# A change to a kernel

A Trainium2 kernel in raw Bass. Each change is traced through the code before it is run; then its result is given, and at the end why.

## The inputs

From the reference program:

~~~python
D_MODEL = 1024
BATCH = 1
SEQ = 2048
DEPTH = 2
A_EXPAND = 2
A_WIDTH = A_EXPAND * D_MODEL
A_GROUPS = 8
A_GROUP_DIM = A_WIDTH // A_GROUPS
CHUNK = 128
HEAD_DIM = 64
Q_HEADS = D_MODEL // HEAD_DIM
KV_HEADS = 2
Q_PER_KV = Q_HEADS // KV_HEADS
WINDOW = 128
ROPE_THETA = 10000.0
EPS = 1e-6
kernel_name = "yoco_gmlp_swa_sink_hybrid"
_drawn_inputs = setup_inputs
def setup_inputs(seed: int = 0) -> dict:
    key = jax.random.key(seed)
    ks = jax.random.split(key, 24)
    na = DEPTH // 2
    nb = DEPTH - na
    D = D_MODEL
    f32 = jnp.float32
    nrm = lambda k, shape, s: jax.random.normal(k, shape, f32) * s
    x = nrm(ks[0], (BATCH, SEQ, D), 1.0)
    c = nrm(ks[1], (BATCH, D), 1.0)
    positions = jnp.broadcast_to(jnp.arange(SEQ, dtype=jnp.int32)[None, :], (BATCH, SEQ))
    return {
        "x": x,
        "c": c,
        "positions": positions,
        "a_norm": 1.0 + nrm(ks[2], (na, D), 0.02),
        "a_ada_w": nrm(ks[3], (na, D, 3 * D), 0.5 * D ** -0.5),
        "a_ada_b": nrm(ks[4], (na, 3 * D), 0.01),
        "a_w_in": nrm(ks[5], (na, D, 3 * A_WIDTH), D ** -0.5),
        "a_ln_g": 1.0 + nrm(ks[6], (na, A_WIDTH), 0.02),
        "a_ln_b": nrm(ks[7], (na, A_WIDTH), 0.02),
        "a_w_s": nrm(ks[8], (na, A_GROUPS, CHUNK, CHUNK), CHUNK ** -0.5),
        "a_b_s": 1.0 + nrm(ks[9], (na, A_GROUPS, CHUNK), 0.02),
        "a_w_out": nrm(ks[10], (na, A_WIDTH, D), A_WIDTH ** -0.5),
        "kv_norm": 1.0 + nrm(ks[11], (D,), 0.02),
        "w_kv": nrm(ks[12], (D, 2 * KV_HEADS * HEAD_DIM), D ** -0.5),
        "b_norm": 1.0 + nrm(ks[13], (nb, D), 0.02),
        "b_ada_w": nrm(ks[14], (nb, D, 3 * D), 0.5 * D ** -0.5),
        "b_ada_b": nrm(ks[15], (nb, 3 * D), 0.01),
        "b_w_in": nrm(ks[16], (nb, D, 2 * Q_HEADS * HEAD_DIM), D ** -0.5),
        "b_sinks": nrm(ks[17], (nb, Q_HEADS), 0.5),
        "b_w_out": nrm(ks[18], (nb, Q_HEADS * HEAD_DIM, D), (Q_HEADS * HEAD_DIM) ** -0.5),
        "final_norm": 1.0 + nrm(ks[19], (D,), 0.02),
    }
def setup_inputs(seed=0):
    import zlib
    import numpy as np
    out = dict(_drawn_inputs(seed))
    spreads = {}
    factors = {'a_norm': 8.0,
     'a_ada_b': 8.0,
     'a_ln_g': 25.585,
     'a_ln_b': 24.779,
     'a_b_s': 8.0,
     'kv_norm': 25.763,
     'b_norm': 25.378,
     'b_ada_b': 8.0,
     'b_sinks': 64.0,
     'final_norm': 7.924}
    for name, (base, spread) in spreads.items():
        noise = np.random.default_rng([zlib.crc32(name.encode()), seed]).standard_normal(out[name].shape)
        drawn = base * np.exp(spread * noise) if base else spread * noise
        out[name] = __import__('jax').numpy.asarray(drawn.astype(out[name].dtype))
    for name, factor in factors.items():
        out[name] = (out[name] * factor).astype(out[name].dtype)
    return out
~~~

## The kernel

This version passes the check below. Parts that the changes do not touch are left out, as marked.

~~~python
import concourse.bass as bass
from concourse import mybir
from contextlib import ExitStack
F32 = mybir.dt.float32
F32R = mybir.dt.float32r
I32 = mybir.dt.int32
U32 = mybir.dt.uint32
ALU = mybir.AluOpType
ACT = mybir.ActivationFunctionType
AXIS_X = mybir.AxisListType.X
P = 128
D = 1024
SEQ = 2048
WIDTH = 2 * D
KT = D // P
T = 512
NG = SEQ // T
NC = T // P
# ... lines 19 to 39 left out
FACTORS = [("B", 0, 0), ("T", 2), ("T", 3), ("B", 1, 0), ("T", 0), ("B", 1, 1), ("T", 1)]
# ... lines 41 to 85 left out
    for ku in range(2):
# ... lines 87 to 93 left out
SPLIT_HERE = {u: n for n, u in enumerate(w for w in range(FIRST_B) if not kept_split(w))}
REST_VECTOR = {u: n for n, u in enumerate(w for w in SPLIT_HERE if rest_by_vector(w))}
REST_POOL = {u: n for n, u in enumerate(w for w in SPLIT_HERE if not rest_by_vector(w))}
def pieces_in(u):
    return 4 if of_blocks(u) else 8
# ... lines 99 to 103 left out
def b_slots():
    edges = [32, 120, 211, 312, B_PIECES - 26, B_PIECES]
    slots, first = [], 0
    for edge, count in zip(edges, [PRO_SLOTS] + [STEPS] * NG + [TAIL_SLOTS]):
# ... lines 108 to 110 left out
        first = edge
# ... lines 112 to 119 left out
    taken, before, last, turn = [], [], {}, [0, 1]
# ... lines 121 to 133 left out
        last[b] = u
    return taken, before
BUFFER, BEFORE = buffers()
# ... lines 137 to 141 left out
    kind, g, n, ku = B_UNITS[u - FIRST_B]
# ... lines 143 to 157 left out
COMBS = [(0, 1, "a", 0, 0), (0, 2, "a", 1, 1), (0, 3, "a", 2, 0), (0, 4, "a", 3, 1), (0, 4, "v", 0, 2),
# ... lines 159 to 182 left out
    return sum(1 for s, (g, _) in enumerate(SPLIT_STAGES) if g <= i and SPLIT_SLOT[s] == m)
# ... lines 184 to 188 left out
    kind, g, n, ku = B_UNITS[u - FIRST_B]
# ... lines 190 to 193 left out
    kind, g, n, ku, k = unit_of(pc)
# ... lines 195 to 213 left out
ROW_C, ROW_AN, ROW_AB, ROW_KVN, ROW_BN, ROW_LNG, ROW_LNB, ROW_BB = 0, 8, 16, 32, 40, 48, 64, 80
ROWS, FIRST_ROWS = 96, 32
ADA_RING = 7
# ... lines 217 to 222 left out
def yoco_kernel(nc, x, c, positions, a_norm, a_ada_w, a_ada_b, a_w_in, a_ln_g, a_ln_b, a_w_s, a_b_s,
# ... lines 224 to 226 left out
    with ctx:
# ... lines 228 to 231 left out
        K = 1024
# ... lines 233 to 245 left out
        whi = [place(f"w_hi{p}", w_at, [4, 512], F32R) for p, w_at in enumerate(whis_at)]
        wlo = [place(f"w_lo{p}", w_at, [4, 512], F32R) for p, w_at in enumerate(raws_at)]
# ... lines 248 to 254 left out
        adw = place("adw", y_at, [ADA_RING, D], F32)
# ... lines 256 to 261 left out
        hfw = place("hfw", y_at + 16 * K, [KT, T], F32)
# ... lines 263 to 301 left out
        hfx = place("hfx", hfx_at, [2, T], F32)
# ... lines 303 to 324 left out
        stats = place("stats", region(NC * 4 * 6 * 4), [NC, 4, 6], F32)
# ... lines 326 to 332 left out
        sc = small("sc", KT)
        sct = small("sct", KT)
        ga, sa, gb, sb_ = small("ga", KT), small("sa", KT), small("gb", KT), small("sb", KT)
        lngh, lnbh = small("lngh", FT), small("lnbh", FT)
        mv = place("mv", region(32), [NC, 2], F32)
        v_rs, v_nm, v_tmp = small("v_rs", NC), small("v_nm", NC), small("v_tmp", NC)
        ssq, x_rs, x_tmp = small("ssq", NC), small("x_rs", NC), small("x_tmp", NC)
        ssq1, r1, r1t = small("ssq1", NC), small("r1", NC), small("r1t", NC)
        ssq2, r2, r2t, r2u = small("ssq2", 2 * NC), small("r2", NC), small("r2t", NC), small("r2u", NC)
# ... lines 342 to 344 left out
        mhalf = small("mhalf", NC)
# ... lines 346 to 348 left out
        ps = ctx.enter_context(nc.psum_tensor("ps", [P, 4096], F32))
        def bank(b, n=512, at=0):
            return ps[:, 512 * b + at:512 * b + at + n]
        tables = nc.dram_tensor("rope_tables", [NG, P, 2, T], F32).ap()
        x1d = nc.dram_tensor("x1_kept", [NG - 1, P, NC, D], F32).ap()
# ... lines 354 to 360 left out
        def sem(name, per_group=0):
            s = ctx.enter_context(nc.semaphore(name))
            per[name] = per_group
            return s
        def at(name, i, k):
            return per[name] * i + k
# ... lines 367 to 369 left out
        ada_in = [sem(f"ada_in{n}") for n in range(ADA_RING)]
# ... lines 371 to 373 left out
        xk_in, hb_in = [sem(f"xk_in{n}", 16) for n in range(3)], [sem(f"hb_in{n}", 16) for n in range(4)]
        xr_in, hb0_in = sem("xr_in", 16), sem("hb0_in")
        split_in, split_out = [sem(f"split_in{n}") for n in range(2)], [sem(f"split_out{n}") for n in range(2)]
        comb_in, comb_out = [sem(f"comb_in{n}") for n in range(4)], [sem(f"comb_out{n}") for n in range(4)]
        sw_in = [sem(f"sw_in{n}") for n in range(2)]
        oz_in, oz_out = [sem(f"oz_in{n}", 16) for n in range(2)], [sem(f"oz_out{n}") for n in range(2)]
# ... lines 380 to 385 stand in the diff
        kt_full = sem("kt_full", 1)
        s_full, pt_full, pv_full = sem("s_full"), sem("pt_full"), sem("pv_full")
        w_hi, split_hi = sem("w_hi"), sem("split_hi")
        act_pro = sem("act_pro")
        x_sq, h_hi = sem("x_sq", 1), sem("h_hi", 8)
        v_gelu, u_gelu, z_tanh, y_hi = sem("v_gelu", 16), sem("u_gelu", 16), sem("z_tanh", 16), sem("y_hi", 16)
# ... lines 392 to 400 left out
        w_lo, split_lo, comb_lo = sem("w_lo"), sem("split_lo"), sem("comb_lo")
# ... lines 402 to 405 left out
        dve_pro, ada_used, split_gated = sem("dve_pro"), sem("ada_used"), sem("split_gated")
        h_lo = sem("h_lo", 8)
# ... lines 408 to 420 left out
        tab_ready, ga_done, rs_done = sem("tab_ready"), sem("ga_done"), sem("rs_done")
# ... lines 422 to 453 left out
        ROW_SOURCES = (((ROW_C, c), (ROW_AN, a_norm), (ROW_AB, a_ada_b[:, 0:2 * D])),
                       ((ROW_LNG, a_ln_g), (ROW_LNB, a_ln_b), (ROW_BN, b_norm), (ROW_BB, b_ada_b[:, 0:2 * D]),
                        (ROW_KVN, kv_norm.rearrange("(o n) -> o n", o=1))))
        def load_rows(eng, k):
            for at_row, src in ROW_SOURCES[k]:
                n, first = src.shape[1] // P, at_row - FIRST_ROWS * k
                eng.dma_start(rows[k][first:first + n, :], src.rearrange("o (r q) -> (o r) q", q=P)) \
# ... lines 461 to 489 left out
        def _(sp):
# ... lines 491 to 495 left out
            def a_half(u, hh):
# ... lines 497 to 514 left out
                elif product_of(u) is not None:
                    sv, m = product_of(u)
                    _, rows_half, cols_half = FACTORS[m]
# ... lines 518 to 553 left out
            def load_comb(c):
                _, _, whose, n, m = COMBS[c]
                if comb_before(c):
                    sp.wait_ge(comb_out[m], comb_out_before(c))
                elif m == 0:
                    sp.wait_ge(xt_full, 8)
                elif m >= 2:
                    sp.wait_ge(ada_used, 6 * KT)
# ... lines 562 to 566 left out
            def keep_comb(c):
                _, _, whose, n, m = COMBS[c]
# ... lines 569 to 579 left out
            def a_stage(i, q):
                first = uz_unit(i, 0, 0) - 8
# ... lines 582 to 601 left out
                if s is not None:
                    if i == 0:
                        sp.wait_ge(ada_used, 6 * KT)
                    load_split(s)
            def unit(u):
                if BUFFER[u] == 2:
                    sp.wait_ge(y_done, at("y_done", group_of(u) - (product_of(u) is not None), 8))
                elif BUFFER[u] == 3:
                    i = group_of(u)
                    sp.wait_ge(piece_done, PIECES_BY[uz_unit(i, 0, 0)])
                    sp.wait_ge(comb_out[0], combs_out(0, 0))
                for hh in range(2):
                    if BEFORE[u] is not None:
                        sp.wait_ge(piece_done, pieces(BEFORE[u], freed(BEFORE[u], hh)))
                    if u < FIRST_B:
                        a_half(u, hh)
                    else:
                        b_half(u, hh)
            def load_x(n):
                if n >= 1:
                    sp.wait_ge(xt_full, at("xt_full", n - 1, 8))
                    sp.wait_ge(v_gelu, at("v_gelu", n - 1, 16))
                    sp.wait_ge(comb_out[0], combs_out(0, 0))
                    sp.wait_ge(piece_done, pieces(ao_block(n - 1, 1, 0), 4))
                sp.dma_start(xs[:], x[0, T * n:T * n + T, :].rearrange("(c p) d -> p c d", p=P)).then_inc(x_in, 16)
            def load_residual(i):
                if i == NG - 1:
                    sp.wait_ge(xt_full, at("xt_full", i, 8))
                    sp.wait_ge(v_gelu, at("v_gelu", i, 16))
                    sp.wait_ge(piece_done, pieces(ao_block(i, 1, 0), 4))
# ... lines 632 to 636 left out
            def load_ada(n):
                piece, kt = n // KT, n % KT
                if n >= ADA_RING:
                    sp.wait_ge(ada_used, n - ADA_RING + 1)
                w = (a_ada_w if piece < 3 else b_ada_w)[0]
                sp.dma_start(adw[:, n % ADA_RING, :], w[P * kt:P * kt + P, D * (piece % 3):D * (piece % 3) + D]) \
                    .then_inc(ada_in[n % ADA_RING], 16)
            def keep_turned(i, kt):
                m, _ = stage_of(i, kt)
# ... lines 646 to 653 left out
            def load_xk(g, part):
                first, n = ((0, 4), (4, 2), (6, 2))[part]
# ... lines 656 to 668 left out
            for i in range(NG):
# ... lines 670 to 685 left out
                for n in range(2, 16):
# ... lines 687 to 697 left out
                    if i == NG - 1 and n == 14:
                        sp.wait_ge(piece_done, pieces(ao_block(i, 5, 1), 4))
# ... lines 700 to 713 left out
            for s, slot in enumerate(SLOTS):
# ... lines 715 to 722 left out
                for k, pc in enumerate(slot):
                    u = FIRST_B + pc // 8
                    for hh in range(2):
                        if freed(u, hh) == pc % 8 + 1 and u + 2 < UNITS:
                            sp.wait_ge(piece_done, pieces(u, freed(u, hh)))
                            b_half(u + 2, hh)
                    kind, ug, n, ku, q = unit_of(pc)
                    if kind == "qz" and n == 3 and q == 7 and ug >= 1:
                        sp.wait_ge(piece_done, b_pieces(pc + 1))
                        load_oz(ug - 1, ku)
                    if kind == "qz" and n == 3 and ug == 0 and (q == 7 or (ku == 1 and q == 3)):
                        sp.wait_ge(piece_done, b_pieces(pc + 1))
                        load_xk(1, ku if q == 7 and ku == 0 else 1 if q == 3 else 2)
                    if kind == "b" and n == 1 and ug < NG - 2 and (q == 7 or (ku == 1 and q == 3)):
                        sp.wait_ge(piece_done, b_pieces(pc + 1))
                        load_xk(ug + 2, ku if q == 7 and ku == 0 else 1 if q == 3 else 2)
                    if kind == "kv" and q % 2 == 1 and (ug >= 1 or q >= 4):
                        sp.wait_ge(piece_done, b_pieces(pc + 1))
# ... lines 741 to 773 left out
        def _(pool):
# ... lines 775 to 802 left out
            g.tensor_tensor(freq[:], freq[:], sign[:], ALU.mult).then_inc(pool_pro, 1)
            def lo(u, halves=(0, 1)):
# ... lines 805 to 807 left out
                for hh in halves:
                    rows_ = slice(2 * hh, 2 * hh + 2)
                    pool.wait_ge(w_hi, 2 * SPLIT_HERE[u] + hh + 1)
                    g.tensor_tensor(wlo[p][:, rows_], raw[p][:, rows_], whi[p][:, rows_].bitcast(F32),
                                    ALU.subtract).then_inc(w_lo, 1)
# ... lines 813 to 847 left out
            def rstd(dst_, src, tmp, signal):
# ... lines 849 to 851 left out
                g.tensor_tensor(dst_, tmp, mhalf[:, 0:tmp.shape[1]], ALU.pow).then_inc(signal, 1)
# ... lines 853 to 865 left out
            for i in range(NG):
# ... lines 867 to 871 left out
                else:
                    pool.wait_ge(piece_done, PIECES_BY[FIRST[i]])
                    pool.wait_ge(xt_full, at("xt_full", i, 8))
                    s_sums(0)
                    pool.wait_ge(h_hi, at("h_hi", i, 8))
# ... lines 877 to 911 left out
                if i == NG - 1:
                    pool.wait_ge(piece_done, PIECES_BY[FIRST_B])
# ... lines 914 to 935 left out
            def tasks(pc):
# ... lines 937 to 942 left out
                if chunk is not None:
# ... lines 944 to 947 left out
                    g.tensor_scalar(r2u[:, k:k + 1], ssq2[:, NC + k:NC + k + 1], 1.0 / D, r2t[:, k:k + 1],
                                    ALU.mult, ALU.add)
# ... lines 950 to 962 left out
        def _(act):
# ... lines 964 to 968 left out
            def hi(u, halves=(0, 1)):
                if kept_split(u):
                    return
                p = BUFFER[u]
                for hh in halves:
                    rows_ = slice(2 * hh, 2 * hh + 2)
                    act.wait_ge(raw_in[2 * p + hh], landed(u))
                    s_.activation(whi[p][:, rows_], raw[p][:, rows_], ACT.Copy).then_inc(w_hi, 1)
# ... lines 977 to 996 left out
            def s_round(i, s, halves=(0, 1)):
                for q in halves:
                    act.wait_ge(s_sum, s_summed(i, s, q))
                    tiles = slice(2 * q, 2 * q + 2)
# ... lines 1001 to 1006 left out
            def x_squares(n):
                for cnk in range(NC):
# ... lines 1009 to 1015 left out
            def x1_squares(n):
# ... lines 1017 to 1020 left out
                for k, cnk in enumerate((2, 3, 0, 1) if n == NG - 1 else range(NC)):
                    if n == NG - 1:
                        act.wait_ge(ao_read, at("ao_read", n, 5 + k))
                    last = squares(x1_of(n)[:, cnk, :], ssq1[:, cnk:cnk + 1],
                                   junk[1][:] if n < NG - 1 else x1[:, cnk, :])
                last.then_inc(x1_sq, 1)
# ... lines 1027 to 1035 stand in the diff
                m, before = stage_of(i, kt)
                act.wait_ge(t1_full, at("t1_full", i, kt + 1))
                if before:
                    act.wait_ge(xk_out[m], 16 * before)
                    act.wait_ge(hb_out[m], 16 * before)
                s_.activation(xks[m][:, 0, :], bank(b), ACT.Copy, scale=vec[:, ROW_KVN + kt:ROW_KVN + kt + 1])
                s_.activation(hbs[m][:, 0, :], bank(b), ACT.Identity, bias=sb_[:, kt:kt + 1], scale=gb[:, kt:kt + 1]) \
                    .then_inc(t1_hi, 1)
            def v_chunk(j, cnk):
                return vy[:, 2048 * j:2048 * j + 2048].rearrange("p (g c n) -> p g c n", g=2, c=NC)[:, :, cnk, :]
            def x_scale(n):
                act.wait_ge(x_rstd, at("x_rstd", n, 1))
                act.drain()
                for cnk in range(NC):
# ... lines 1050 to 1054 left out
            act.wait_ge(ga_done, 1)
# ... lines 1056 to 1066 left out
            for i in range(NG):
                if i == 0:
                    for j in range(4):
                        hi(v_unit(0, 2 * j + 2))
                        for cnk in range(NC):
                            act.wait_ge(piece_done, pieces(v_unit(0, 2 * j + 1), 2 * cnk + 2))
# ... lines 1073 to 1084 left out
                def v_blocks(sv):
                    for c in range(2):
                        act.wait_ge(piece_done, pieces(v_unit(i, 7 * sv), 3 + c))
# ... lines 1088 to 1114 left out
                def factor_round(m, q):
                    if m >= 2:
                        act.wait_ge(piece_done, pieces(ao_block(i, m - 2, q), 4))
# ... lines 1118 to 1126 left out
                def out_keep(m):
                    for c in range(2):
                        act.wait_ge(piece_done, pieces(ao_block(i, m, 1), 3 + c))
# ... lines 1130 to 1141 left out
                for g in range(GROUPS):
# ... lines 1143 to 1155 left out
                    for ft in range(2):
                        act.wait_ge(piece_done, pieces(uz_unit(i, g, 1), 2 * ft + 2))
                        s_.activation(gu[:, ft, :], bank(ft), ACT.Gelu_apprx_tanh).then_inc(u_gelu, 1)
                    for ft in range(2):
                        act.wait_ge(piece_done, pieces(uz_unit(i, g, 1), 2 * ft + 6))
# ... lines 1161 to 1211 left out
            def oz_round(a):
                g, hg = a // STEPS, a % STEPS // 4
                for m in range(2):
# ... lines 1215 to 1222 left out
                    else:
                        there = oz_tile(g, n)
                        if n >= 4:
                            act.wait_ge(piece_done, b_pieces(8 * B_AT[("b", g - 1, 1, 0)] + 8))
# ... lines 1227 to 1231 left out
            def tasks(pc):
                kind, g, n, ku, k = unit_of(pc)
                if kind == "kv" and k == 7:
                    if g >= 1:
                        act.wait_ge(vf_shifted, g)
                    for cnk in range(NC):
                        if cnk < 3:
                            act.wait_ge(kv_full, at("kv_full", g, cnk + 1))
                        else:
                            act.wait_ge(piece_done, b_pieces(pc + 1))
                        s_.activation(kvf[:, cnk + 1, :], bank(cnk, 2 * P), ACT.Copy).then_inc(kv_copied, 1)
                tile = gate_at(pc)
                if tile is not None:
                    g1, m = tile
                    act.wait_ge(piece_done, b_pieces(pc + 1))
# ... lines 1247 to 1253 left out
                if tile is not None:
# ... lines 1255 to 1261 left out
                    whole = wh[(8 * g2 + m) % 3]
                    s_.activation(qs[0:64, 2 * m, :], whole[0:64, :], ACT.Copy, scale=SCALE)
                    s_.activation(qs[64:P, 2 * m + 1, :], whole[64:P, :], ACT.Copy, scale=SCALE).then_inc(q_hi, 1)
                kind, q, n, k = column_at(pc - 1)
                if kind == "b":
                    act.wait_ge(bo_read, at("bo_read", q, 4 * n + k + 1))
                    squares(xr_of(q, k)[:, 512 * n:512 * n + 512], ssq2[:, NC * n + k:NC * n + k + 1], junk_b[:]) \
# ... lines 1269 to 1272 left out
            def kv_round(g, kh):
                rows_, cols_ = slice(64 * kh, 64 * kh + 64), slice(P + HEAD * kh, P + HEAD * kh + HEAD)
# ... lines 1275 to 1278 left out
            def kv_double(g, kh):
                here_, there = slice(64 * kh, 64 * kh + 64), slice(64 - 64 * kh, 128 - 64 * kh)
# ... lines 1281 to 1329 left out
        def _(dve):
            v = nc.vector
            def cols(row, n):
                return vec[:, row:row + n]
# ... lines 1334 to 1336 left out
            v.scalar_tensor_tensor(sct[:], sct[:], 1.0, cols(ROW_C, KT), ALU.add, ALU.mult)
            dve.drain()
            v.tensor_scalar(sc[:], sct[:], 0.5, None, ALU.mult)
            dve.wait_ge(rows_full, 1)
            v.tensor_copy(vec[:, FIRST_ROWS:ROWS], bank(2, ROWS - FIRST_ROWS))
            dve.drain()
            v.tensor_scalar(lngh[:], cols(ROW_LNG, FT), 0.5, None, ALU.mult)
# ... lines 1344 to 1350 stand in the diff
                    dve.wait_ge(ada_in[n % ADA_RING], 16 * (n // ADA_RING + 1))
                    if kt == 0:
                        if piece == 2:
                            dve.wait_ge(ada_mm, 1)
                        elif piece >= 4:
                            dve.wait_ge(ada_mm, piece - 1)
                        v.tensor_scalar(there, rows_, sc[:, 0:1], None, ALU.mult).then_inc(ada_used, 1)
                    else:
                        v.scalar_tensor_tensor(there, rows_, sc[:, kt:kt + 1], there,
                                               ALU.mult, ALU.add).then_inc(ada_used, 1)
            def ada_columns(shift, scale, row_bias, row_norm, g_dst, s_dst, signal=None):
                v.tensor_tensor(s_dst, shift, cols(row_bias, KT), ALU.add)
                v.tensor_tensor(g_dst, scale, cols(row_bias + KT, KT), ALU.add)
                dve.drain()
                last = v.scalar_tensor_tensor(g_dst, g_dst, 1.0, cols(row_norm, KT), ALU.add, ALU.mult)
                if signal is not None:
                    last.then_inc(signal, 1)
                dve.drain()
            def x1_scale(n):
                for cnk in range(NC):
                    if cnk == 0:
                        if n < NG - 1:
                            dve.wait_ge(x1_out, at("x1_out", n, 64))
                        dve.wait_ge(x1_rstd, at("x1_rstd", n, 1))
                    last = v.tensor_scalar(x1[:, cnk, :], x1_of(n)[:, cnk, :], r1[:, cnk:cnk + 1], None, ALU.mult)
# ... lines 1376 to 1389 stand in the diff
                turn = (0.25, 0.0)[m]
                dve.drain()
                if m == 0:
                    dve.wait_ge(pool_pro, 3)
                    if j >= 1:
                        dve.wait_ge(tab_out, 16 * j)
                    dve.wait_ge(pos_in, at("pos_in", j, 16))
                    v.tensor_scalar(tabi[:].bitcast(F32), tabi[:], freq[:], None, ALU.mult)
                    dve.drain()
                angle, out_ = tabi[:].bitcast(F32), tabo[:, m, :]
                v.tensor_scalar(tabs[:], angle, 1.0 / TWO_PI, turn, ALU.mult, ALU.add)
                dve.drain()
                v.tensor_scalar(out_, tabs[:], MAGIC, None, ALU.add)
                dve.drain()
                v.tensor_scalar(tabs[:], out_, -MAGIC, None, ALU.add)
                dve.drain()
                v.scalar_tensor_tensor(out_, tabs[:], -C1, angle, ALU.mult, ALU.add)
                dve.drain()
                v.scalar_tensor_tensor(out_, tabs[:], -C2, out_, ALU.mult, ALU.add)
                dve.drain()
                v.scalar_tensor_tensor(out_, tabs[:], -C3, out_, ALU.mult, ALU.add)
                dve.drain()
                v.tensor_scalar(out_, out_, turn * TWO_PI, PI_BELOW, ALU.add, ALU.min)
# ... lines 1413 to 1416 left out
            def turned_rest(i, kt, b):
                m, _ = stage_of(i, kt)
                dve.wait_ge(t1_hi, at("t1_hi", i, kt + 1))
                v.scalar_tensor_tensor(xks[m][:, 1, :], bank(b), vec[:, ROW_KVN + kt:ROW_KVN + kt + 1],
                                       xks[m][:, 0, :].bitcast(F32), ALU.mult, ALU.subtract)
                dve.drain()
                v.tensor_scalar(bank(b), bank(b), gb[:, kt:kt + 1], sb_[:, kt:kt + 1], ALU.mult, ALU.add)
# ... lines 1424 to 1426 left out
            def gate_split(i, q):
# ... lines 1428 to 1433 left out
                v.tensor_tensor(wsr[m][:], wsr[m][:], gate_b[:, None, 512 * n:512 * n + 512].broadcast_to([P, 2, T]),
                                ALU.mult).then_inc(split_gated, 1)
            def take_up(i, n, cnk, there):
                half = slice(512 * n, 512 * n + 512)
                dve.drain()
                v.tensor_tensor(there, there, gate_a[:, half], ALU.mult)
                dve.drain()
                v.tensor_tensor(x1_of(i)[:, cnk, half], x1_of(i)[:, cnk, half], there, ALU.add) \
                    .then_inc(ao_read, 1)
            def out_there(i, m, c):
                dve.wait_ge(piece_done, pieces(ao_block(i, m, 1), 3 + c))
                return bank(OUT_BANK[m] + c)
            def out_add(i, m, c, there, base):
                product = out_there(i, m, c)
                dve.drain()
                v.tensor_tensor(there[:, c, :], base[:, c, :], product, ALU.add).then_inc(out_sum, 1)
            def out_done(i, m, c, base, n, cnk):
                product = out_there(i, m, c)
                dve.drain()
                v.tensor_tensor(product, base[:, c, :], product, ALU.add)
# ... lines 1454 to 1478 left out
            for i in range(NG):
# ... lines 1480 to 1485 left out
                def block_out(sv, m, *outs):
                    b = (0 if m % 2 == sv else 2)
                    for c in range(2):
                        dve.wait_ge(piece_done, pieces(v_unit(i, 7 * sv + m), 3 + c))
# ... lines 1490 to 1530 left out
                if i == 0:
# ... lines 1532 to 1542 left out
                    v.tensor_tensor(gate_a[:], gate_a[:], ps[:, 3072:4096], ALU.add).then_inc(dve_pro, 1)
# ... lines 1544 to 1559 left out
                    v.tensor_tensor(gate_b[:], gate_b[:], ps[:, 2048:3072], ALU.add).then_inc(dve_pro, 1)
# ... lines 1561 to 1571 left out
                v.scalar_tensor_tensor(v_nm[:], mv[:, :, 0], -1.0, v_rs[:], ALU.mult, ALU.mult).then_inc(v_shift, 1)
# ... lines 1573 to 1577 left out
                def uz_group(g):
# ... lines 1579 to 1588 left out
                    for ft in range(2):
                        dve.wait_ge(mix_full, at("mix_full", i, 2 * g + ft + 1))
                        v.scalar_tensor_tensor(gu[:, ft, :].rearrange("p (c t) -> p c t", c=NC),
# ... lines 1592 to 1594 left out
                                               ALU.mult, ALU.add).then_inc(mix_used, 1)
                    dve.drain()
                    v.tensor_tensor(vy[:, 1024 * g:1024 * g + 1024].rearrange("p (f t) -> p f t", f=2),
                                    wz[:], gu[:], ALU.mult).then_inc(y_done, 1)
# ... lines 1599 to 1605 left out
                def factor_sum(s, q):
                    even0, even1, odd0, odd1 = y_block(0, 0, q), y_block(1, 0, q), y_block(0, 1, q), y_block(1, 1, q)
                    dve.drain()
                    if s == 3:
                        dve.wait_ge(piece_done, pieces(ao_block(i, 0, q), 4))
# ... lines 1611 to 1684 left out
            def rope_start(b, n, whole, read):
                dve.drain()
                v.tensor_tensor(whole[:], bank(b), cs[:, 0, :], ALU.mult)
                v.tensor_tensor(tt[n % 2][:], bank(b), cs[:, 1, :], ALU.mult).then_inc(read, 1)
            def rope_end(n, whole, done):
                dve.wait_ge(sw_in[n % 2], 64 * (n // 2 + 1))
                dve.drain()
                v.tensor_tensor(whole[:], whole[:], zo[n % 2][:], ALU.add).then_inc(done, 1)
# ... lines 1693 to 1722 left out
            def tasks(pc):
                kind, g, n, cnk = column_at(pc)
                if kind == "b":
                    dve.wait_ge(piece_done, b_pieces(pc + 1))
# ... lines 1727 to 1740 left out
                if tile is not None:
                    g3, m = tile
                    dve.wait_ge(piece_done, b_pieces(pc + 1))
# ... lines 1744 to 1749 left out
                if tile is not None:
                    g3, m = tile
                    whole = wh[(8 * g3 + m) % 3]
# ... lines 1753 to 1765 left out
                if cnk is not None:
# ... lines 1767 to 1770 left out
                    v.scalar_tensor_tensor(xr_of(q, k), xr_of(q, k), r2[:, k:k + 1], fn[:],
                                           ALU.mult, ALU.mult).then_inc(final, 1)
            def gated_output(a):
# ... lines 1774 to 1777 left out
                v.tensor_tensor(obt[0:64], high[:, :, 0, :], ot[0:64], ALU.add)
                v.tensor_tensor(obt[64:P], high[:, :, 1, :], ot[64:P], ALU.add)
                dve.drain()
                gated = zg[:, f0:f0 + 2, P * blk:P * blk + P]
                v.scalar_tensor_tensor(gated, obt[:], 0.5, gated, ALU.mult, ALU.mult).then_inc(o_done, 1)
            for s, slot in enumerate(SLOTS):
                a = s - PRO_SLOTS
                if 0 <= a < ATT:
# ... lines 1786 to 1793 left out
                    if g == 0 and blk == 0:
                        v.tensor_tensor(both[:, :, P:2 * P], both[:, :, P:2 * P],
                                        bias0[:, None, :].broadcast_to([P, 4, P]), ALU.add)
# ... lines 1797 to 1836 left out
        def _(pe):
            t_ = nc.tensor
            def split3(dst_, stat, mov, start, stop):
                t_.matmul(dst_, stat[0], mov[0], start=start, stop=False)
                t_.matmul(dst_, stat[0], mov[1], start=False, stop=False)
                return t_.matmul(dst_, stat[1], mov[0], start=False, stop=stop)
            pe.wait_ge(pool_pro, 1)
            for k, (n, signal) in enumerate(((FIRST_ROWS, pe_pro), (ROWS - FIRST_ROWS, rows_full))):
                pe.wait_ge(rows_in[k], 16 * len(ROW_SOURCES[k]))
# ... lines 1846 to 1856 stand in the diff
                    last = t_.matmul(bank(b + n), ones[:], acc[ACC_OF[piece]][:, 512 * n:512 * n + 512], start=True, stop=True)
                last.then_inc(ada_mm, 1)
            def x_transposes(n, kt):
                b = kt % 4 if n else 4 + kt % 4
# ... lines 1861 to 1867 stand in the diff
                    last = t_.transpose(bank(b, P, P * cnk), xs[:, cnk, P * kt:P * kt + P], ident[:])
                last.then_inc(xt_full, 1)
            def x1_transposes(i, kt, b):
                pe.wait_ge(x1_norm, at("x1_norm", i, 1))
                if i == NG - 1:
                    if kt == 2:
# ... lines 1874 to 1876 left out
                elif kt >= 2:
                    pe.wait_ge(turned, at("turned", i, kt - 1))
                for cnk in range(NC):
                    last = t_.transpose(bank(b, P, P * cnk), x1[:, cnk, P * kt:P * kt + P], ident[:])
                last.then_inc(t1_full, 1)
            ada_columns(0, 0, P)
# ... lines 1883 to 1889 stand in the diff
                pe.wait_ge(h_hi, 8)
                for g in range(GROUPS):
                    last = t_.transpose(ps[:, 2048 + P * g:2048 + P * g + P], wsn[:, g, :], ident[:])
                last.then_inc(pe_pro, 1)
            def spatial_row_sums():
                pe.wait_ge(dve_pro, 2)
                for n in range(2):
# ... lines 1897 to 1904 stand in the diff
                            pe.wait_ge(raw_in[2 * BUFFER[u] + hh], landed(u))
                        else:
                            pe.wait_ge(*((w_lo2, 2 * REST_VECTOR[u] + hh + 1) if rest_by_vector(u)
                                         else (w_lo, 2 * REST_POOL[u] + hh + 1)))
                        if half_there is not None:
                            half_there(hh)
                    if hh == 0 and bank_free is not None:
                        bank_free(j)
                    for m in range(2):
                        last = piece(j, 2 * hh + m)
                    last.then_inc(piece_done, 1)
                    if after is not None:
                        after(k)
            def feature(u, ku, b, tile):
                p = BUFFER[u]
                def piece(j, k):
                    kt = 4 * ku + k
                    return split3(bank(b + j), (whi[p][:, k, P * j:P * j + P], wlo[p][:, k, P * j:P * j + P]),
                                  (tile[:, kt, 0, :], tile[:, kt, 1, :]), kt == 0, kt == KT - 1)
                return piece
            def token(u, b, tile_of, start, stop, first_token=0):
                p = BUFFER[u]
                def piece(cnk, k):
                    tok = slice(first_token + P * cnk, first_token + P * cnk + P)
                    tile = tile_of(k)
                    return split3(bank(b + cnk), (tile[:, 0, tok], tile[:, 1, tok]),
                                  (whi[p][:, k, :], wlo[p][:, k, :]), start and k == 0, stop and k == 3)
                return piece
            for i in range(NG):
                def v_slab(j):
# ... lines 1935 to 1953 stand in the diff
                    for m in range(PRODUCTS):
                        u, b = v_unit(i, 7 * sv + m), (0 if m % 2 == sv else 2)
                        def bank_free(c):
                            if m <= 1 and sv == 0:
                                pe.wait_ge(h_hi, at("h_hi", i, 5 + b + c))
# ... lines 1959 to 1966 left out
                        if sv == 0 and m <= 1:
                            pe.wait_ge(h_lo, at("h_lo", i, 4 * m + 4))
                        def half_there(hh):
                            if sv == 0 and m in (2, 4, 5, 6):
                                pe.wait_ge(s_lo, s_parts(i, {2: 0, 4: 1, 5: 2, 6: 3}[m], hh))
                        unit(u, token(u, b, rows_of[m], True, True, QT if m == 1 else 0), bank_free, half_there=half_there)
                if i == 0:
# ... lines 1974 to 1980 left out
                    ada_columns(3, 6, 0)
                    v_slab(3)
                    ada_columns(4, 6, KT)
# ... lines 1984 to 1988 left out
                for g in range(GROUPS):
                    def bank_free(j):
# ... lines 1991 to 1998 left out
                    for ku in range(2):
                        u = uz_unit(i, g, ku)
                        unit(u, feature(u, ku, 0, h), bank_free if ku == 0 else None)
# ... lines 2002 to 2004 left out
                    for ft in range(2):
# ... lines 2006 to 2009 left out
                        for cnk in range(NC):
                            last = t_.matmul(bank(4 + ft, P, P * cnk), vs[:, cnk, P * ft:P * ft + P], wst[:, g, :],
# ... lines 2012 to 2015 left out
                def project_blocks():
                    for m, q in OUT_ORDER:
                        u = ao_block(i, m, q)
                        def bank_free(c):
# ... lines 2020 to 2034 left out
                        def next_x(k):
                            x_transposes(i + 1, 4 * q + k)
# ... lines 2037 to 2040 left out
            def logits(a):
# ... lines 2042 to 2048 left out
                for n in range(4):
                    dst_ = ps[:, 2048 + 256 * n:2304 + 256 * n]
# ... lines 2051 to 2075 left out
            def values(a):
# ... lines 2077 to 2084 left out
                t_.matmul(bank(7), dst[:, blk, kh, :], pt[:, 3, :], start=False, stop=True).then_inc(pv_full, 1)
# ... lines 2086 to 2114 left out
            def kv_piece(u, g, kt):
# ... lines 2116 to 2121 left out
                for cnk in range(NC):
                    if kt == 0:
                        start_free("kv", g, 0, cnk)
                    tok = slice(P * cnk, P * cnk + P)
# ... lines 2126 to 2129 left out
                last.then_inc(piece_done, 1)
            def b_piece(pc):
# ... lines 2132 to 2137 left out
                if k in starts(u):
                    pe.wait_ge(raw_in[2 * BUFFER[u] + hh], landed(u))
# ... lines 2140 to 2150 left out
                if kind == "b":
                    b = 4 if g == NG - 1 and n == 1 else 0
                    piece = token(u, b, lambda kk: oz_tile(g, 4 * ku + kk), ku == 0, ku == 1)
                else:
                    piece = feature(u, ku, 0, hb0 if g == ku == 0 and n < 2 else r)
                for m in range(2):
                    last = piece(j, 2 * hh + m)
                last.then_inc(piece_done, 1)
# ... lines 2159 to 2191 left out
~~~

## The check

Each version is built for the chip and then run in the instruction-level simulator with its race detector on. The run must end, and the outputs must be finite and agree with the reference within bounds. A version can fail by a data race, a semaphore race, a deadlock, NaN or inf, wrong values, a read of memory that it has not written, or a refusal by the build. The simulator fills memory that was never written with NaN and refuses most reads of bytes that still belong to an earlier tile. The race detector takes semaphore waits and drains, with what follows from them, as order. Queue order serves between TensorE's matmuls and transposes, except in the row-tile case below; on another engine it does not order a compute instruction's write after an earlier compute instruction's read, whatever the distance. It also counts as data races, when nothing orders them, two engines on one PSUM bank and 32-partition quadrant, reads included; two matmuls from different row tiles of one tiling mode into one bank and quadrant; and two Pool instructions in which different Q7 cores both read or both write the same 16 partitions, the cores being counted from each operand's start partition. A wait on an engine's compute instruction covers its earlier compute instructions. Most reads of SBUF or PSUM bytes last written under another tensor's name are refused, padding included.

## Change 1, to the kernel above

~~~diff
--- before.py
+++ after.py
@@ -380,6 +380,7 @@
         y_out = sem("y_out", 64)
         piece_done, kv_full = sem("piece_done"), sem("kv_full", 3)
         pe_pro, ada_mm, rows_full = sem("pe_pro"), sem("ada_mm"), sem("rows_full")
+        ada_last = sem("ada_last")
         xt_full = sem("xt_full", 8)
         mix_full = sem("mix_full", 16)
         t1_full = sem("t1_full", 8)
@@ -1027,9 +1028,7 @@
             def h_round(n, kt):
                 b = kt % 4 if n else 4 + kt % 4
                 act.wait_ge(xt_full, at("xt_full", n, kt + 1))
-                if n == 0 and kt >= 2:
-                    act.wait_ge(h_lo, kt - 1)
-                for dst_ in (hfw[:, kt, :] if n else hfx[:, kt % 2, :], h[:, kt, 0, :]):
+                for dst_ in (hfw[:, kt, :], h[:, kt, 0, :]) if n else (h[:, kt, 0, :],):
                     last = s_.activation(dst_, bank(b), ACT.Identity, bias=sa[:, kt:kt + 1], scale=ga[:, kt:kt + 1])
                 last.then_inc(h_hi, 1)
             def turned_round(i, kt, b):
@@ -1344,7 +1343,7 @@
             v.tensor_scalar(lnbh[:], cols(ROW_LNB, FT), 0.5, None, ALU.mult)
             def ada_sum(piece):
                 there = acc[ACC_OF[piece]][:]
-                for kt in range(KT):
+                for kt in range(KT - 1 if piece == 1 else KT):
                     n = KT * piece + kt
                     rows_ = adw[:, n % ADA_RING, :]
                     dve.drain()
@@ -1376,14 +1375,25 @@
                     if cnk == NC - 1:
                         last.then_inc(x1_norm, 1)
             def h_rest(n, kt):
+                whole = hfw[:, kt, :] if n else hfx[:, kt % 2, :]
+                if n == 0:
+                    dve.wait_ge(xt_full, kt + 1)
+                    v.tensor_scalar(whole, bank(4 + kt % 4), ga[:, kt:kt + 1], sa[:, kt:kt + 1], ALU.mult, ALU.add)
+                    dve.drain()
                 dve.wait_ge(h_hi, at("h_hi", n, kt + 1))
-                whole = hfw[:, kt, :] if n else hfx[:, kt % 2, :]
                 v.tensor_tensor(h[:, kt, 1, :], whole, h[:, kt, 0, :].bitcast(F32), ALU.subtract) \
                     .then_inc(h_lo, 1)
             ada_sum(0)
             ada_sum(1)
             dve.wait_ge(ada_mm, 2)
-            ada_columns(bank(0, KT, P), bank(0, KT, P + KT), ROW_AB, ROW_AN, ga[:], sa[:], ga_done)
+            v.tensor_tensor(ga[:], bank(0, KT, P + KT), cols(ROW_AB + KT, KT), ALU.add)
+            v.tensor_tensor(sa[:], bank(0, KT, P), cols(ROW_AB, KT), ALU.add)
+            dve.drain()
+            dve.wait_ge(ada_last, 1)
+            v.tensor_tensor(ga[:], ga[:], bank(1, KT), ALU.add).then_inc(ada_used, 1)
+            dve.drain()
+            v.scalar_tensor_tensor(ga[:], ga[:], 1.0, cols(ROW_AN, KT), ALU.add, ALU.mult).then_inc(ga_done, 1)
+            dve.drain()
             for kt in range(KT):
                 h_rest(0, kt)
             def table(j, m):
@@ -1846,11 +1856,18 @@
                 t_.transpose(bank(2 * k, n), rows[k][0:n, :], ident[0:n, 0:n]).then_inc(signal, 1)
             def ada_columns(piece, b, col):
                 pe.wait_ge(pool_pro, 2)
-                pe.wait_ge(ada_used, KT * (piece + 1))
+                n = KT * (piece + 1) - 1
+                pe.wait_ge(ada_used, n if piece == 1 else n + 1)
                 for m in range(KT):
                     last = t_.matmul(bank(b, 1, col + m), acc[ACC_OF[piece]][:, P * m:P * m + P], ones[:, 0:1],
                                      start=True, stop=True)
                 last.then_inc(ada_mm, 1)
+                if piece == 1:
+                    pe.wait_ge(ada_in[n % ADA_RING], 16 * (n // ADA_RING + 1))
+                    for m in range(KT):
+                        last = t_.matmul(bank(1, 1, m), adw[:, n % ADA_RING, P * m:P * m + P], sc[:, KT - 1:KT],
+                                         start=True, stop=True)
+                    last.then_inc(ada_last, 1)
             def ada_rows(piece, b):
                 pe.wait_ge(ada_used, KT * (piece + 1))
                 for n in range(2):
@@ -1861,7 +1878,7 @@
                 if kt == 0:
                     pe.wait_ge(x_scaled, at("x_scaled", n, 1))
                 if kt >= 4:
-                    pe.wait_ge(h_hi, at("h_hi", n, kt - 3))
+                    pe.wait_ge(h_hi if n else h_lo, at("h_hi", n, kt - 3))
                 elif n >= 1:
                     pe.wait_ge(out_sum, out_sums(n - 1, 8 + 2 * min(kt, 1)))
                 for cnk in range(NC):
@@ -1883,7 +1900,7 @@
             for kt in range(4):
                 x_transposes(0, kt)
             ada_columns(1, 0, P + KT)
-            for _ in range(20):
+            for _ in range(12):
                 t_.transpose(bank(3, P), ident[:], ident[:])
             def spatial_transposes():
                 pe.wait_ge(pool_mask, 1)
@@ -1897,8 +1914,8 @@
                     last = t_.matmul(bank(4 + n), ones[:], wst[:, 4 * n:4 * n + 4, :].rearrange("p g t -> p (g t)"),
                                      start=True, stop=True)
                 last.then_inc(pe_pro, 1)
-            def unit(u, piece, bank_free=None, after=None, half_there=None):
-                for k in range(pieces_in(u)):
+            def unit(u, piece, bank_free=None, after=None, half_there=None, first=0):
+                for k in range(first, pieces_in(u)):
                     j, hh = order(u, k)
                     if k in starts(u):
                         if kept_split(u):
@@ -1935,19 +1952,32 @@
                     def bank_free(cnk):
                         if j >= 1:
                             pe.wait_ge(v_gelu, 4 * j + cnk - 3)
-                        elif cnk == 0:
-                            pe.wait_ge(h_lo, 2)
-                    def last_x(k):
-                        if k < 4:
-                            x_transposes(0, 4 + k)
-                        if k == 3:
-                            pe.wait_ge(h_lo, 4)
+                    def first_tiles(u):
+                        p = BUFFER[u]
+                        pe.wait_ge(w_lo, 2 * REST_POOL[u] + 1)
+                        for kt in range(2):
+                            pe.wait_ge(h_hi, kt + 1)
+                            for cnk in range(NC):
+                                tok = slice(P * cnk, P * cnk + P)
+                                t_.matmul(bank(cnk), h[:, kt, 0, tok], whi[p][:, kt, :], start=kt == 0, stop=False)
+                                t_.matmul(bank(cnk), h[:, kt, 0, tok], wlo[p][:, kt, :], start=False, stop=False)
+                        pe.wait_ge(h_lo, 2)
+                        for cnk in range(NC):
+                            tok = slice(P * cnk, P * cnk + P)
+                            for kt in range(2):
+                                last = t_.matmul(bank(cnk), h[:, kt, 1, tok], whi[p][:, kt, :], start=False, stop=False)
+                            last.then_inc(piece_done, 1)
+                            x_transposes(0, 4 + cnk)
+                        pe.wait_ge(h_lo, 4)
                     for ku in range(2):
                         u = v_unit(0, 2 * j + ku)
+                        if j == ku == 0:
+                            first_tiles(u)
                         if j >= 1 or ku == 1:
                             pe.wait_ge(h_lo, 4 * ku + 4)
                         unit(u, token(u, 0, lambda k: h[:, 4 * ku + k], ku == 0, ku == 1),
-                             bank_free if ku == 0 else None, last_x if j == ku == 0 else None)
+                             bank_free if ku == 0 else None,
+                             first=4 if j == ku == 0 else 0)
                 def v_blocks(sv):
                     rows_of = (lambda k: h[:, k], lambda k: h[:, 4 + k], lambda k: s2[:, k], lambda k: h[:, 4 + k],
                                lambda k: s1[:, k], lambda k: s4[:, k], lambda k: s3[:, k])
~~~

### Trace

1. Hunks in order.
- New semaphore `ada_last`.
- ACT `h_round`: for n = 0 the wait on `h_lo` and the write of `hfx` go; ACT reads `bank(4 + kt % 4)` and writes only `h[:, kt, 0, :]`, then increments `h_hi`.
- DVE `ada_sum`: piece 1 sums 7 tiles (n = 8..14).
- DVE `h_rest`: for n = 0 DVE waits on `xt_full`, reads `bank(4 + kt % 4)`, writes `hfx[:, kt % 2, :]`, drains, then waits on `h_hi`. The `ada_columns` call is written out, with an added read of `bank(1, KT)` after `ada_last` that increments `ada_used`.
- PE `ada_columns`: piece 1 waits for `ada_used` 15; eight matmuls of `adw` slot 1 with `sc[:, 7:8]` into bank 1.
- PE `x_transposes`: for n = 0, kt ≥ 4 waits on `h_lo`.
- Dummy transposes into bank 3: 20 become 12.
- `unit` gains `first`.
- `v_slab(0)`: `first_tiles` replaces pieces 0..3 of the first unit; banks 0..3, and the transposes kt = 4..7 into banks 4..7.

2. `ada_used` counts. Piece 0 gives 1..8 (n = 0..7). Piece 1 gives 9..15 (n = 8..14). PE waits `n if piece == 1`, with n = 8·2 − 1 = 15: met after the last sum into `acc`. Value 16 comes from the new `tensor_tensor` on `bank(1, KT)`, behind `ada_last`. `load_ada(22)` refills slot 22 % 7 = 1 and waits for 22 − 7 + 1 = 16, so it follows the PE read of slot 1. Piece 2 continues at 17, and the totals such as `6 * KT` are unchanged. All increments still come from DVE.

3. The new PE matmuls. The wait is `ada_in[1] >= 16 * (15 // 7 + 1)` = 48: loads n = 1, 8, 15. `load_ada(15)` needs `ada_used >= 9`, reached at n = 8, so there is no cycle. Shapes: stationary [128, 128] fp32, moving [128, 1] fp32, output one column in PSUM, the same form as the matmul on `acc` and `ones[:, 0:1]`. `sc` was written by DVE before the `ada_sum` instructions that PE has waited on. Each matmul has `start=True`: it clears bits and not data, so columns 0..7 of bank 1 all keep their values. The result adw[:, block m]ᵀ · sc[:, 7] is the missing eighth term of the scale. `ga` = partial + bias + last term, then (ga + 1) · norm, with drains between the dependent writes. `ga_done` comes after a drain that follows the `sa` write, so ACT sees both. The arithmetic holds.

4. Later writes to banks 0 and 1. `first_tiles` writes `bank(cnk)` after `pe.wait_ge(h_hi, 1)`. `h_hi` follows `act.wait_ge(ga_done, 1)`, and `ga_done` follows DVE's reads of banks 0 and 1. That chain orders the overwrite. While DVE reads bank 0 after `ada_mm >= 2`, PE writes banks 1 and 3 only.

5. The readers of bank 4 at n = 0, kt = 0. ACT: `act.wait_ge(ga_done, 1)`, `act.wait_ge(xt_full, 1)`, then two operands of interest, `s_.activation(h[:, 0, 0, :], bank(4), ...)`. The lines between 1056 and 1066 that call `h_round(0, kt)` are left out; the removed code had DVE wait on `h_hi` for the `hfx` write, so these rounds ran ahead of DVE's `h_rest`. DVE: increments `ga_done`, drains, `dve.wait_ge(xt_full, 1)`, then `v.tensor_scalar(whole, bank(4), ...)`. The wait `dve.wait_ge(h_hi, kt + 1)` stands after that read and its drain.

6. Does anything order ACT's read of bank 4 against DVE's read of it? For ACT first, DVE would need `h_hi >= 1` before its read; its only waits there are `ada_last`, `ada_mm` and `xt_full`, all from PE before any `h_hi` wait. For DVE first, ACT would need a DVE increment issued after that read; the next one is `h_lo` 1, which itself needs `h_hi >= 1`, so ACT cannot wait on it. Both reads are released by `ga_done` and `xt_full` alone, and both cover all 128 partitions and 512 columns of bank 4. The Trainium skill, "PSUM — Partial Sum Buffer", states that two engines on one bank and quadrant collide, a ScalarE read with a VectorE read included, and that the readers get wrong data. The check counts this as a data race.

7. The other trips. kt = 1: DVE has seen `h_hi >= 1` only, and ACT's read of bank 5 raises `h_hi` to 2: unordered. kt = 4: PE rewrites bank 4 after `h_lo >= 1`, which covers both reads of kt = 0; then both engines wait for `xt_full >= 5` and read again, DVE having seen `h_hi >= 4`. kt = 7: bank 7, DVE has seen 7, ACT's read gives 8. Every trip has the same conflict.

8. Removed waits. `act.wait_ge(h_lo, kt - 1)` protected `hfx`, which ACT no longer writes at n = 0. On DVE, `hfx[:, 0]` is read by the subtraction at kt = 0 and rewritten at kt = 2; the `dve.drain()` of kt = 1 lies between them. `pe.wait_ge(h_lo, 2)` in `bank_free` and `h_lo >= 4` in `last_x` both return inside `first_tiles`.

9. Progress. PE issues transposes 0..3 (`xt_full` = 4) before `ada_columns(1, ...)`. `first_tiles` needs `h_hi` 1, 2 and `h_lo` 2, all reachable from `xt_full` ≤ 4. `x_transposes(0, 4 + cnk)` needs `h_lo >= at("h_hi", 0, kt - 3)` = 1..4, also reachable. `w_lo >= 2 * REST_POOL[u] + 1` is the first half, rows 0..1, and Pool waited on `w_hi` before it, which covers `whi`. Whether this unit is in `REST_POOL` depends on `rest_by_vector`, which is left out. No cycle shows in the printed lines.

10. Accumulation in `first_tiles`. Bank cnk gets `start=True` once, at kt = 0, on hi·whi; then hi·wlo, the kt = 1 pair, and lo·whi for kt = 0, 1: six products, as two `split3` calls give. Each group has its own bank. `piece_done` rises four times, as pieces 0..3 did. `order` and `starts` are left out, so the match of k = 4..7 with hh = 1 is not checked here. The last reads of `whi[p][:, 0:2]` and `wlo` precede the fourth increment.

11. Weighing. Counts, values and waits for the ada path close. The one fault found is certain for the detector on every schedule: DVE's new read of `bank(4 + kt % 4)` is placed before its `h_hi` wait, so ACT and DVE read the same PSUM bank and quadrants without order, first at kt = 0 on bank 4. The forecast is a failure by data race.

Verdict before the run: it fails with a data race (chance of passing: 3 in 100).

### Result

The version failed with a data race.

~~~text
PsumBankConflict: PSUM bank conflict (core 0): Activation READ(ps) and the earlier DVE READ(ps) both use PSUM bank 4, partitions 0-31, and nothing orders them: the earlier instruction is DVE instruction #26 and engine Activation is only synchronized with DVE instructions through #25.
Prior Instruction I-6894 : DVE TensorScalarPtr wait:S[xt_full]>=1 out=[dt.float32@hfx_129_set:[[1024, 128], [1, 512]]] in=[dt.float32@ps_set+2048:[[4096, 128], [1, 512]], dt.float32@ga_168_set:[[8, 128], [1, 1]], dt.float32@sa_169_set:[[8, 128], [1, 1]]] op0=AluOpType.mult reverse0=False op1=AluOpType.add reverse1=False apply_transpose=False is_tensor_scalar_addr=False is_scalar_tensor_tensor=False is_tensor_tensor_scan=False negate_second_output=False 
Current Instruction I-3657 : ACT Activation wait:S[xt_full]>=1 out=[dt.float32r@h_61_set:[[8192, 128], [1, 512]]] in=[dt.float32@ps_set+2048:[[4096, 128], [1, 512]], dt.float32@sa_169_set:[[8, 128], [1, 1]], dt.float32@ga_168_set:[[8, 128], [1, 1]], 0] func=ActivationFunctionType.Identity  update:S[h_hi]++1
~~~

## Trying a fix

Steps 5 to 7 found this: I-6894 is DVE's `tensor_scalar` in `h_rest`, I-3657 ACT's `h_round` read of bank 4, both behind `xt_full` 1. The repair must put ACT's read first, so `h_hi` moves above DVE's read, as `turned_rest` waits for `t1_hi`.

~~~diff
--- before.py
+++ after.py
@@ -1377,9 +1377,8 @@
             def h_rest(n, kt):
                 whole = hfw[:, kt, :] if n else hfx[:, kt % 2, :]
+                dve.wait_ge(h_hi, at("h_hi", n, kt + 1))
                 if n == 0:
-                    dve.wait_ge(xt_full, kt + 1)
                     v.tensor_scalar(whole, bank(4 + kt % 4), ga[:, kt:kt + 1], sa[:, kt:kt + 1], ALU.mult, ALU.add)
                     dve.drain()
-                dve.wait_ge(h_hi, at("h_hi", n, kt + 1))
                 v.tensor_tensor(h[:, kt, 1, :], whole, h[:, kt, 0, :].bitcast(F32), ALU.subtract) \
                     .then_inc(h_lo, 1)
~~~

`h_hi` at kt + 1 completes ACT's read and, through ACT's own wait, the PE transposes. `h_lo` then covers both reads before PE refills banks 4 to 7. `spatial_transposes` must come after `v_slab(0)`, which waits for `h_lo` 8, so its rewrite of banks 4 and 5 is ordered too. No count changes and no cycle appears. What remains is a fault hidden in left-out users of `hfx` or in `order` and `starts`; that weighs little. Chance of passing: 86 in 100.

The patched version passed the check.

The run confirms that the order from ACT's read to DVE's, and the progress of that chain, hold in the simulator; the patched version was not run on a chip. The patch cures the fault and keeps the rest of the change. It gives up the overlap of the two reads of each bank at n = 0. The try's "must" is too strong: a further semaphore raised by DVE's read, with ACT waiting on it, would order the pair as well. The forecast's remark on `hfx`, `order` and `starts` is a guess at left-out lines.

## Why change 1 failed

The rule is that two engines may not use one PSUM bank and 32-partition quadrant unordered, reads included. The check states it; the Trainium skill, "PSUM — Partial Sum Buffer", reports an error status and mostly wrong data on trn2. A chip would meet that collision whenever the two reads overlap in time (not run). In the passing kernel only ACT read the bank, and DVE read `hfx` after `h_hi`.

The trace in hindsight. Steps 5 and 6 decided it and their finding holds, with the right pair, bank and trip. Step 6 is loose in three places. Its list of DVE's waits omits earlier ones such as `rows_full` and `ada_in`, the latter raised by DMA; none of them can follow `h_hi`, since ACT's rounds wait for `ga_done`. In "released by `ga_done` and `xt_full` alone", DVE raises `ga_done` and does not wait on it. For "the readers get wrong data", the skill page says that they mostly do. Step 5 inferred the left-out `h_round(0, kt)` calls; the message confirms ACT's read behind `xt_full>=1`. Steps 9 and 10 left `rest_by_vector`, `order` and `starts` open; the patched version keeps those lines and passes, which settles them for the simulator only. The message reports only the conflict at kt = 0, so the later trips of step 7 rest on the code alone.

To carry over. When a change gives a second engine an access, even a read, to a PSUM bank and 32-partition quadrant that another engine uses, check that the two are ordered, in either direction, by a wait that follows from the completion of the one that goes first; a shared wait on the TensorE producer does not order two readers.
